# A change to a kernel

A Trainium2 kernel in raw Bass. Each change is traced through the code before it is run; then its result is given, and at the end why.

## The inputs

From the reference program:

~~~python
D_MODEL = 1024
BATCH = 1
SEQ = 256
DEPTH = 2
D_MIX = D_MODEL
RET_HEADS = 4
RET_HEAD_DIM = 128
RET_WIDTH = RET_HEADS * RET_HEAD_DIM
RET_CHUNK = 128
GDN_HEADS = 4
GDN_HEAD_DIM = 128
GDN_WIDTH = GDN_HEADS * GDN_HEAD_DIM
GDN_CHUNK = 64
CONV_K = 5
D_FF = 2816
MEM_LEN = 256
XATTN_HEADS = 4
XATTN_HEAD_DIM = D_MODEL // XATTN_HEADS
ROPE_BASE = 10000.0
NORM_EPS = 1e-6
N_SUBLAYERS = 4
IN_COLS = 4 * RET_WIDTH + 4 * GDN_WIDTH + 4 * GDN_HEADS
IN_SPLITS = (RET_WIDTH, 2 * RET_WIDTH, 3 * RET_WIDTH, 4 * RET_WIDTH,
             4 * RET_WIDTH + 3 * GDN_WIDTH, 4 * RET_WIDTH + 4 * GDN_WIDTH,
             4 * RET_WIDTH + 4 * GDN_WIDTH + 2 * GDN_HEADS)
DEPTH_2 = 1
SSM_EXPAND = 2
SSM_D_INNER = SSM_EXPAND * D_MODEL
SSM_HEAD_DIM = 64
SSM_N_HEADS = SSM_D_INNER // SSM_HEAD_DIM
SSM_N_GROUPS = 4
SSM_D_STATE = 128
SSM_CONV = 4
SSM_CHUNK = 128
SSM_CONV_DIM = SSM_D_INNER + 2 * SSM_N_GROUPS * SSM_D_STATE
ATT_HEAD_DIM = 128
ATT_HEADS_PER_GROUP = 4
def setup_inputs(seed=0):
    out = dict(first_inputs(seed))
    for name, value in second_inputs(seed + 1).items():
        if name != "x":
            out[name + "_2"] = value
    return out
def setup_inputs(seed=0):
    import zlib
    import numpy as np
    out = dict(_drawn_inputs(seed))
    spreads = {}
    factors = {'gdn_norm': 3.676,
     'norm_mix_2': 3.123,
     'b_gate_2': 22.393,
     'conv_b_2': 8.0,
     'd_skip_2': 30.528,
     'ssm_norm_2': 5.119,
     'norm_ffn_2': 3.335}
    for name, (base, spread) in spreads.items():
        noise = np.random.default_rng([zlib.crc32(name.encode()), seed]).standard_normal(out[name].shape)
        drawn = base * np.exp(spread * noise) if base else spread * noise
        out[name] = __import__('jax').numpy.asarray(drawn.astype(out[name].dtype))
    for name, factor in factors.items():
        out[name] = (out[name] * factor).astype(out[name].dtype)
    return out
~~~

## The kernel

This version passes the check below. Parts that the changes do not touch are left out, as marked.

~~~python
from contextlib import ExitStack
import numpy as np
import concourse.bass as bass
from concourse import mybir
F32 = mybir.dt.float32
F32R = mybir.dt.float32r
I32 = mybir.dt.int32
AF = mybir.ActivationFunctionType
ALU = mybir.AluOpType
AX = mybir.AxisListType.X
P = 128
SEQ = 256
NT = SEQ // P
D = 1024
KT = D // P
FF = 2816
CH = FF // 256
# ... lines 18 to 24 left out
FFN_UNITS = 3 * CH
# ... lines 26 to 85 left out
    def count(self, name, k=1):
        self.n[name] = self.n.get(name, 0) + k
        return self.n[name]
# ... lines 89 to 92 left out
def build(nc, a, out):
    ctx = ExitStack()
    with ctx:
        def sb(name, shape, dt=F32):
            return ctx.enter_context(nc.sbuf_tensor(name, shape, dt))
        class Sems(dict):
            def __missing__(self, name):
                self[name] = ctx.enter_context(nc.semaphore(name))
                return self[name]
        sems = Sems()
        whi = [sb(f"whi{i}", [P, UNIT], F32R) for i in range(RING)]
        land0 = nc.sbuf_base
        sb("landing", [P, LAND * UNIT])
        raw = [nc.alloc_sbuf_tensor_at(f"raw{i}", [P, UNIT], F32, offset=land0 + 4 * UNIT * i) for i in range(LAND)]
        wlo = [nc.alloc_sbuf_tensor_at(f"wlo{i}", [P, UNIT], F32R, offset=land0 + 4 * UNIT * i) for i in range(LAND)]
        x = sb("x", [P, NT, D])
# ... lines 109 to 114 stand in the diff
        sb("h_region", [P, 2048])
        hT = [nc.alloc_sbuf_tensor_at(("hT_hi", "hT_lo")[i], [P, 4, SEQ], F32R, offset=h_base + 4096 * i) for i in range(2)]
        lowerT = nc.alloc_sbuf_tensor_at("lowerT", [P, 16, P], F32, offset=h_base)
        rows = sb("rows", [P, 3, D])
        cst = sb("cst", [P, C_LEN])
        lvl = sb("lvl", [P, 2 * LEVELS * P], mybir.dt.bfloat16)
        msk4 = sb("msk4", [P, 4, P], mybir.dt.bfloat16)
        small = sb("small", [P, 488])
# ... lines 123 to 129 stand in the diff
        LI = cst[:, C_LI:C_LI + P]
        def view(off, *dims):
            n = int(np.prod(dims))
            v = arena[:, off:off + n]
            if len(dims) == 2:
                return v.rearrange("p (a b) -> p a b", a=dims[0])
            if len(dims) == 3:
                return v.rearrange("p (a b c) -> p a b c", a=dims[0], b=dims[1])
# ... lines 138 to 143 stand in the diff
        ub = view(6192, NT, D)
        tmpn = view(8240, NT, D)
        junk = view(10288, D)
        memx = view(11312, NT, D)
        sq = view(0, 8, 256)
        cout = view(3120, 12, 256)
        rqT = view(6192, 4, 256)
        rkT = view(7216, 4, 256)
# ... lines 152 to 155 left out
        kx = view(11312, KT, 256)
# ... lines 157 to 176 left out
        ab = [hT[i][:, 0, 0:P] for i in range(2)]
        abT = view(2560, SEQ)
        qx = view(0, KT, 256)
# ... lines 180 to 210 left out
        mixed = view(4096, KT, 256)
# ... lines 212 to 220 left out
        wdt = [hT[i][:, 0, :] for i in range(2)]
# ... lines 222 to 228 left out
        block = ctx.enter_context(nc.Block())
        @block.sync
        def _(sp):
# ... lines 232 to 241 left out
            for n in range(3, N_UNITS):
                if n >= LAND:
                    sp.wait_ge(sems["unit_done"], n - LAND + 1)
# ... lines 245 to 250 left out
        def _(pool):
# ... lines 252 to 267 left out
            for n in range(N_UNITS):
                pool.wait_ge(sems["w_hi"], p.count("w_hi"))
                for c in range(0, UNIT, UNIT // 4):
                    k = slice(c, c + UNIT // 4)
                    r = pool.tensor_tensor(wlo[n % LAND][:, k], raw[n % LAND][:, k], whi[n % RING][:, k].bitcast(F32),
                                           ALU.subtract)
                r.then_inc(sems["w_lo"], 1)
                if n - 17 in mix0:
                    pool.wait_ge(sems["unit_done"], n - 1)
# ... lines 277 to 283 left out
        def _(act):
            p = Prog(act)
            state = {"split": 0, "row": 0}
            def fn(o, i, f, **k):
                return act.activation(o, i, f, **k)
            def split(k=1):
                for _ in range(k):
                    n = state["split"]
                    if n >= N_UNITS:
                        return
                    s, b = n % RING, n % LAND
                    act.wait_ge(sems[f"raw_landed{b}"], p.count(f"raw_landed{b}", 16))
                    if n >= RING:
                        act.wait_ge(sems["unit_done"], p.value("unit_done", n - RING + 1))
                    fn(whi[s][:], raw[b][:], AF.Copy).then_inc(sems["w_hi"], 1)
                    state["split"] += 1
            def split_to(u):
                split(max(0, min(u + RING, N_UNITS) - state["split"]))
# ... lines 302 to 324 left out
            def post_root(t, half, last):
                def rows_ready(h):
                    if 2 * t + h < 3:
                        act.wait_ge(sems["rows_done"], p.count("rows_done"))
                    else:
                        act.wait_ge(sems["unit_done"], last + 1)
# ... lines 331 to 342 left out
            def u_hi(t):
                for h in range(2):
                    b = 4 + 2 * t + h
                    act.wait_ge(sems[f"act_bank{b}"], p.count(f"act_bank{b}"))
                    fn(uT[0][:, 4 * h:4 * h + 4, t * P:(t + 1) * P], bank[b][:, :].rearrange("p (a b) -> p a b", a=4), AF.Copy)\
                        .then_inc(sems["u_hi"], 1)
            def boundary(half, last):
# ... lines 350 to 356 left out
                split()
                u_hi(1)
                split()
            def hi_parts(dst, banks):
                for n, b in enumerate(banks):
                    act.wait_ge(sems[f"act_bank{b}"], p.count(f"act_bank{b}"))
                    fn(dst[0][:, 2 * n:2 * n + 2, :], bank[b][:, :].rearrange("p (a b) -> p a b", a=2), AF.Copy)\
                        .then_inc(sems["hi_part"], 1)
            def ffn(u0, memory=False, late=None):
                for c in range(CH):
# ... lines 367 to 387 stand in the diff
                        row()
                    if c == CH - 3 and late:
                        late()
                return u0 + 32
            row()
            act.wait_ge(sems["eps_set"], p.count("eps_set"))
            root_table()
            def rotary_tables():
                act.wait_ge(sems["angle"], p.count("angle"))
# ... lines 397 to 401 left out
                fn(cosT[:, :], cosT[:, :], AF.Copy, scale=-2.0, bias=1.0).then_inc(sems["trig"], 1)
# ... lines 403 to 407 left out
            def memory_hi(t, b0):
                for h in range(2):
                    b = b0 + h
                    act.wait_ge(sems[f"act_bank{b}"], p.count(f"act_bank{b}"))
                    fn(mT[0][:, 4 * h:4 * h + 4, t * P:(t + 1) * P], bank[b][:, :].rearrange("p (a b) -> p a b", a=4), AF.Copy)\
                        .then_inc(sems["mem_hi"], 1)
            for L in range(DEPTH):
                base = L * LAYER_UNITS
                if L == 0:
                    first_root(0)
                    split()
                    u_hi(0)
                    first_root(1)
                    split()
                    u_hi(1)
                    split(2)
# ... lines 424 to 426 left out
                act.dma_start(memx, a["mem"]).then_inc(sems["mem_in"], 16)
# ... lines 428 to 436 left out
                def tok_out(j, b):
                    u = m0 + (j if j < 2 else j + 10)
                    act.wait_ge(sems["unit_done"], u + 1)
                    bv = bank[b][:, :].rearrange("p (a b) -> p a b", a=2)
                    if j < 2:
                        fn(rv[:, :, j * 256:(j + 1) * 256], bv, AF.Copy).then_inc(sems["tok_out"], 1)
                    else:
                        fn(osb[:, :, (j - 2) * 256:(j - 1) * 256], bv, AF.Silu).then_inc(sems["tok_out"], 1)
                    split_to(u + 1)
                act.wait_ge(sems["small_in"], p.count("small_in", 16))
                fn(ab[0], small[:, S_AB:S_AB + P], AF.Copy).then_inc(sems["ab_hi"], 1)
# ... lines 448 to 452 left out
                def conv_out(g):
                    act.wait_ge(sems["conv"], p.count("conv", 2))
                    r = fn(cout[:, 4 * g:4 * g + 4, :], cout[:, 4 * g:4 * g + 4, :], AF.Silu)
# ... lines 456 to 460 left out
                for j in range(6):
                    act.wait_ge(sems["unit_done"], m0 + 2 + j + 1)
# ... lines 463 to 486 left out
                def swap(j):
                    u = m0 + 8 + j
                    act.wait_ge(sems["unit_done"], p.value("unit_done", u + 1))
# ... lines 490 to 492 left out
                    fn(sw[j % 2][0:64], bv[64:128], AF.Copy)
                    fn(sw[j % 2][64:128], bv[0:64], AF.Copy).then_inc(sems["swapped"], 1)
# ... lines 495 to 515 left out
                def memory_out(n):
                    u = m0 + 16 + n
                    b = memory_bank[n]
                    act.wait_ge(sems["unit_done"], p.value("unit_done", u + 1))
                    fn(kx[:, 2 * n:2 * n + 2, :] if n < 4 else vx[n - 4],
                       bank[b][:, :].rearrange("p (a b) -> p a b", a=2), AF.Copy)\
# ... lines 522 to 525 left out
                for l in range(FIRST_LEVEL, LAST_LEVEL + 1):
                    for h in range(HEADS):
                        b = product_bank[h]
                        act.wait_ge(sems[f"act_bank{b}"], p.count(f"act_bank{b}"))
                        fn(DT[h], bank[b][:, :].rearrange("p (a b) -> p a b", a=4), AF.Copy)\
# ... lines 531 to 537 left out
                for j in range(4):
                    b = product_bank[j]
                    act.wait_ge(sems[f"act_bank{b}"], p.count(f"act_bank{b}"))
                    fn((ktok if j < 2 else vtok)[:, j % 2, :], bank[b][:, :], AF.Copy).then_inc(sems[f"act_read{b}"], 1)
# ... lines 542 to 548 left out
                for h in range(HEADS):
                    b = step_bank(1, h)
                    act.wait_ge(sems[f"act_bank{b}"], p.count(f"act_bank{b}"))
                    fn(LM[h][:, 0:2, :], bank[b][:, 0:256].rearrange("p (a b) -> p a b", a=2), AF.Copy)\
# ... lines 553 to 572 left out
                def query_out(h):
                    u = m0 + 28 + h
                    act.wait_ge(sems["unit_done"], p.value("unit_done", u + 1))
                    fn(qx[:, 2 * h:2 * h + 2, :], bank[h][:, :].rearrange("p (a b) -> p a b", a=2), AF.Copy)\
# ... lines 577 to 579 left out
                def exponentials_x(h):
                    act.wait_ge(sems["xmax"], p.count("xmax"))
                    nm = st[:, 12 + 2 * h:14 + 2 * h]
                    fn(nm, nm, AF.Copy, scale=-1.0 / 16)
# ... lines 584 to 593 left out
                def probs_out_x(h):
                    b = (0, 1, 4, 5)[h]
                    act.wait_ge(sems[f"act_bank{b}"], p.count(f"act_bank{b}"))
                    fn(pxT[h % 2], bank[b][:, :].rearrange("p (a b) -> p a b", a=2), AF.Copy)\
                        .then_inc(sems[f"act_read{b}"], 1)
                def head_hi_x(h):
                    act.wait_ge(sems[f"act_bank{4 + h}"], p.count(f"act_bank{4 + h}"))
                    fn(uT[0][:, 2 * h:2 * h + 2, :], bank[4 + h][:, :].rearrange("p (a b) -> p a b", a=2), AF.Copy)\
                        .then_inc(sems["hi_part"], 1)
                split_to(m0 + 28)
                for h in range(2):
                    act.wait_ge(sems["unit_done"], m0 + 28 + h + 1)
                    fn(qtok[h], bank[h][:, :].rearrange("p (a b) -> p a b", a=2), AF.Copy).then_inc(sems["q_tok"], 1)
                split_to(m0 + 30)
                for h in range(2):
                    act.wait_ge(sems[f"act_bank{h}"], p.count(f"act_bank{h}"))
                    fn(qx[:, 2 * h:2 * h + 2, :], bank[h][:, :].rearrange("p (a b) -> p a b", a=2), AF.Copy)\
# ... lines 611 to 648 left out
            fn(wdt[0], small[:, Z_WD:Z_WD + 256], AF.Copy).then_inc(sems["wdt_hi"], 1)
            def conv_in(g, j):
                u = b2 + 5 * g + j + (0 if g else 2)
                act.wait_ge(sems["unit_done"], p.value("unit_done", u + 1))
# ... lines 653 to 658 left out
            def conv_silu(g, part):
                act.wait_ge(sems["conv"], p.count("conv", 1 if part else 2))
                v = cout2[g % 2][:, 4:6, :] if part else cout2[g % 2][:, 0:4, :]
                fn(v, v, AF.Silu).then_inc(sems["conv_silu"], 1)
            def z_out(g, j):
                u = b2 + 5 * g + (3 + j if g else j)
                act.wait_ge(sems["unit_done"], u + 1)
                fn(zg[:, :, j * 256:(j + 1) * 256], half2((z_bank if g else first_z_bank)[j]), AF.Silu)\
# ... lines 667 to 682 left out
            for g in range(SSM_GROUPS):
# ... lines 684 to 691 left out
                for c in range(2):
                    b = (1, 7)[c]
                    act.wait_ge(sems[f"act_bank{b}"], p.count(f"act_bank{b}"))
                    fn(xs[:, c, :], bank[b][:, :], AF.Copy).then_inc(sems["xs_out"], 1)
                if g < SSM_GROUPS - 1:
                    conv_in(g + 1, 0)
                else:
                    act.wait_ge(sems["unit_done"], p.value("unit_done", att0 + 1))
                    split_to(att0 + 1)
                act.wait_ge(sems["act_bank0"], p.count("act_bank0"))
                fn(Ssb, bank[0][:, :], AF.Copy).then_inc(sems["act_read0"], 1)
                for hp in range(4):
                    if hp == 2 and g < SSM_GROUPS - 1:
                        conv_in(g + 1, 1)
                    elif hp == 2:
                        act.wait_ge(sems["unit_done"], p.value("unit_done", att0 + 2))
# ... lines 708 to 713 left out
                else:
                    act.wait_ge(sems["unit_done"], p.value("unit_done", att0 + 3))
# ... lines 716 to 720 left out
            def swap(pr, j):
                u = att0 + 9 * pr + j
                act.wait_ge(sems["unit_done"], p.value("unit_done", u + 1))
# ... lines 724 to 726 left out
                fn(sw2[j % 2][0:64], bv[64:128], AF.Copy)
                fn(sw2[j % 2][64:128], bv[0:64], AF.Copy).then_inc(sems["swapped"], 1)
                split_to(u + 1)
            def value_out(pr, g):
                u = att0 + 9 * pr + 6 + g
                act.wait_ge(sems["unit_done"], p.value("unit_done", u + 1))
                fn(va[:, g], half2((6, 7, 6)[g]), AF.Copy).then_inc(sems["tok_out"], 1)
                split_to(u + 1)
            def gate_out(j):
                u = att0 + 18 + j
                act.wait_ge(sems["unit_done"], p.value("unit_done", u + 1))
# ... lines 738 to 750 left out
            def probs_out():
                for g in range(3):
                    b = (6, 7, 0)[g]
                    act.wait_ge(sems[f"act_bank{b}"], p.count(f"act_bank{b}"))
                    fn(PTb[:, g], half2(b), AF.Copy).then_inc(sems["probs_T"], 1)
            def head_out(pr, hh):
                act.wait_ge(sems["act_bank3"], p.count("act_bank3"))
                fn(hT[0][:, 2 * pr + hh, :], bank[3][:, 0:SEQ], AF.Copy).then_inc(sems["hi_part"], 1)
# ... lines 759 to 792 left out
            for n in range(4):
                act.wait_ge(sems["mixed"], p.count("mixed"))
                fn(uT[0][:, 2 * n:2 * n + 2, :], mixed[:, 2 * n:2 * n + 2, :], AF.Copy).then_inc(sems["hi_part"], 1)
# ... lines 796 to 803 left out
        def _(dve):
# ... lines 805 to 812 left out
            def pre_scale(t, w):
# ... lines 814 to 817 left out
                for h in range(2):
                    c = slice(h * 512, (h + 1) * 512)
                    stt(ub[:, t, c], x[:, t, c], r, w[:, c], ALU.mult, ALU.mult).then_inc(sems["u_ready"], 1)
            def u_lo(t, h):
                b = 4 + 2 * t + h
                dve.wait_ge(sems["u_hi"], p.count("u_hi"))
                o = (slice(None), slice(4 * h, 4 * h + 4), slice(t * P, (t + 1) * P))
                tt(uT[1][o], bank[b][:, :].rearrange("p (a b) -> p a b", a=4), uT[0][o].bitcast(F32), ALU.subtract)\
# ... lines 826 to 836 left out
            def post_add(t, h):
                c = slice(h * 512, (h + 1) * 512)
                stt(x[:, t, c], bank[2 * t + h][:, :], st[:, 46 + t:47 + t], x[:, t, c], ALU.mult, ALU.add)\
                    .then_inc(sems[f"x_part{2 * t + h}"], 1)
            def row_add(t, h, last):
                c = slice(h * 512, (h + 1) * 512)
                if 2 * t + h < 3:
                    dve.wait_ge(sems["rows_done"], p.count("rows_done"))
                else:
                    dve.wait_ge(sems["unit_done"], last + 1)
                tt(x[:, t, c], bank[2 * t + h][:, :], x[:, t, c], ALU.add).then_inc(sems[f"x_part{2 * t + h}"], 1)
# ... lines 848 to 862 left out
                u_lo(1, 1)
                p.skip("rows_done", 3)
            def lo_parts(dst, banks):
                for n, b in enumerate(banks):
                    dve.wait_ge(sems["hi_part"], p.count("hi_part"))
                    k = slice(2 * n, 2 * n + 2)
                    tt(dst[1][:, k, :], bank[b][:, :].rearrange("p (a b) -> p a b", a=2), dst[0][:, k, :].bitcast(F32),
                       ALU.subtract).then_inc(sems[f"dve_read{b}"], 1)
            def ffn(u0, memory=False, tables=None):
# ... lines 872 to 888 stand in the diff
                        tables()
            dve.memset(st[:, 60:61], EPS)
            dve.memset(st[:, 61:62], 4 * EPS)
            dve.memset(st[:, 0:60], 0.0).then_inc(sems["eps_set"], 1)
            def rotary_angles():
                dve.wait_ge(sems["cst_in"], p.count("cst_in", 16))
                dve.wait_ge(sems["pos_in"], p.count("pos_in", 16))
                dve.tensor_copy(turns, posi)
                dve.drain()
                ts(angle, turns, cst[:, C_INV:C_INV + 1], None, ALU.mult)
                dve.drain()
                ts(turns, angle, float(1.0 / TWO_PI), 12582912.0, ALU.mult, ALU.add)
                dve.drain()
                ts(turns, turns, 12582912.0, None, ALU.subtract)
# ... lines 903 to 906 left out
                for c in (c1, c2, c3):
                    stt(angle, turns, -c, angle, ALU.mult, ALU.add)
# ... lines 909 to 922 left out
            def memory_lo(t, b0):
                for h in range(2):
                    o = (slice(None), slice(4 * h, 4 * h + 4), slice(t * P, (t + 1) * P))
                    dve.wait_ge(sems["mem_hi"], p.count("mem_hi"))
                    tt(mT[1][o], bank[b0 + h][:, :].rearrange("p (a b) -> p a b", a=4), mT[0][o].bitcast(F32), ALU.subtract)\
                        .then_inc(sems[f"dve_read{b0 + h}"], 1)
            for L in range(DEPTH):
# ... lines 930 to 949 left out
                tt(ab[1], small[:, S_AB:S_AB + P], ab[0].bitcast(F32), ALU.subtract).then_inc(sems["ab_lo"], 1)
                rel = cst[:, C_REL:C_REL + 512].rearrange("p (a b) -> p a b", a=2)
                for h in range(HEADS):
# ... lines 953 to 955 left out
                    tt(dret[h], dret[h], sw[h % 2], ALU.subtract).then_inc(sems["ret_arg"], 1)
                    dve.drain()
                def convolve(j):
                    dve.wait_ge(sems["center_tap"], p.count("center_tap"))
                    for k in (0, 1, 3, 4):
                        n0, n1 = max(0, 2 - k), min(SEQ, SEQ + 2 - k)
                        for i in range(2):
                            o = cout[:, 2 * j + i, n0:n1]
                            r = stt(o, bank[2 + j][:, i * SEQ + n0 + k - 2:i * SEQ + n1 + k - 2], cv[:, 2 * j + i, k:k + 1], o,
                                    ALU.mult, ALU.add)
# ... lines 966 to 968 left out
                def rotate(j):
# ... lines 970 to 975 left out
                    tt(dst, bv, sw[j % 2], ALU.add).then_inc(sems["rotated"], 1)
# ... lines 977 to 984 left out
                def decay_arg(h):
                    b = (3, 4, 7, 7)[h]
                    dve.wait_ge(sems[f"dve_bank{b}"], p.count(f"dve_bank{b}"))
                    for i in range(4):
                        c, dr = i % 2, i // 2
                        r = ts(DT[h][:, i, :], bank[b][:, i * P:(i + 1) * P], gat[:, c, 24 + 4 * dr + h:25 + 4 * dr + h],
                               0.0, ALU.subtract, ALU.min)
# ... lines 992 to 1008 left out
                def ret_center(t):
# ... lines 1010 to 1012 left out
                    dve.tensor_reduce(m, ot, AX, ALU.add)
                    dve.drain()
                    stt(ot, m[:, :, None].to_broadcast((P, 4, P)), -1.0 / P, ot, ALU.mult, ALU.add)\
# ... lines 1016 to 1025 left out
                tt(gat[:, :, 0:8], abk[:, :, 0:8], dtb, ALU.add)
# ... lines 1027 to 1032 left out
                for j in range(4):
                    dve.wait_ge(sems["l2_scale"], p.count("l2_scale"))
                    k = slice(2 * j, 2 * j + 2)
# ... lines 1036 to 1038 left out
                tt(gat[:, :, 0:8], gat[:, :, 0:8], gat[:, :, 8:16], ALU.add)
                ts(gat[:, :, 16:24], gat[:, :, 16:24], 1.0, None, ALU.add)
# ... lines 1041 to 1050 left out
                tt(gat[:, :, 40:48], bc[:, :, 8:16], gat[:, :, 24:32], ALU.subtract).then_inc(sems["dve_read2"], 1)
# ... lines 1052 to 1069 left out
                for g in range(4):
                    q = slice(32 * g, 32 * g + 32)
# ... lines 1072 to 1078 left out
                for i, v in enumerate((lanes[:, :, 16:32], flipped[:, 0:16, :], flipped[:, 16:32, :])):
                    dve.drain()
                    stt(lane_sum if i < 2 else lane_lower, v, lane[1 + i], lane_sum, ALU.mult, ALU.add)
                for j in range(BASE - 1):
# ... lines 1083 to 1089 left out
                    tt(o, o, w, ALU.subtract)
# ... lines 1091 to 1095 left out
                for g in range(4):
                    q = slice(32 * g, 32 * g + 32)
                    dve.transpose(inverse[0][q, :, q].rearrange("p i (q x) -> p x i q", q=2), lanes[q])
                dve.drain()
                for h in range(HEADS):
                    k = slice(4 * h, 4 * h + 4)
# ... lines 1102 to 1104 left out
                for l in range(FIRST_LEVEL, LAST_LEVEL + 1):
                    for h in range(HEADS):
                        b = update_bank[h]
                        dve.wait_ge(sems[f"dve_bank{b}"], p.count(f"dve_bank{b}"))
                        for dr in range(2):
                            o = blocks(transposed(h, dr), l, 1 - dr)
                            r = tt(o, o, compact(bank[b], dr, l), ALU.subtract)
# ... lines 1112 to 1172 left out
                for h in range(HEADS):
# ... lines 1174 to 1176 left out
                    tt(ov, ov, DT[h][:, 0:2, :], ALU.add).then_inc(sems["gdn_out"], 1)
# ... lines 1178 to 1199 left out
                def head_lo_x(h):
                    dve.wait_ge(sems["hi_part"], p.count("hi_part"))
                    tt(uT[1][:, 2 * h:2 * h + 2, :], bank[4 + h][:, :].rearrange("p (a b) -> p a b", a=2),
                       uT[0][:, 2 * h:2 * h + 2, :].bitcast(F32), ALU.subtract).then_inc(sems[f"dve_read{4 + h}"], 1)
# ... lines 1204 to 1219 left out
            tt(wdt[1], small[:, Z_WD:Z_WD + 256], wdt[0].bitcast(F32), ALU.subtract).then_inc(sems["wdt_lo"], 1)
# ... lines 1221 to 1242 left out
            for g in range(SSM_GROUPS):
                if g == 0:
# ... lines 1245 to 1254 left out
                    tt(gs[:, :, 128:160], bc[:, :, 32:64], gs[:, :, 64:96], ALU.subtract).then_inc(sems["dve_read1"], 1)
# ... lines 1256 to 1301 left out
                for c in range(2):
                    b = (1, 7)[c]
                    dve.wait_ge(sems[f"dve_bank{b}"], p.count(f"dve_bank{b}"))
                    tt(ytmp[:, c, :], bank[b][:, :], ytmp[:, c, :], ALU.add).then_inc(sems[f"dve_read{b}"], 1)
# ... lines 1306 to 1319 left out
            def rotate(pr, j):
# ... lines 1321 to 1326 left out
                tt((qa, ka)[kind][:, g], rt2[j % 2], sw2[j % 2], ALU.add).then_inc(sems["rotated"], 1)
# ... lines 1328 to 1335 left out
            for pr in range(2):
# ... lines 1337 to 1355 left out
                tt(by_pattern(gat[:, :, 24:30]), by_pattern(gat[:, :, 18:24]), M[:, :, None, :].to_broadcast((P, 2, 3, 2)),
                   ALU.subtract).then_inc(sems["lse_rel"], 1)
# ... lines 1358 to 1388 left out
            for c in range(4):
                dve.wait_ge(sems["unit_done"], p.value("unit_done", b2 + 46 + 2 * c + 2))
# ... lines 1391 to 1394 left out
            for half in range(2):
                dve.wait_ge(sems["unit_done"], p.value("unit_done", b2 + 54 + half + 1))
                for n in (2 * half, 2 * half + 1):
# ... lines 1398 to 1400 left out
                    tt(mixed[:, 2 * n:2 * n + 2, :], mixed[:, 2 * n:2 * n + 2, :], mixt, ALU.add).then_inc(sems["mixed"], 1)
                dve.drain()
                for n in (2 * half, 2 * half + 1):
                    dve.wait_ge(sems["hi_part"], p.count("hi_part"))
                    k = slice(2 * n, 2 * n + 2)
                    tt(uT[1][:, k, :], mixed[:, k, :], uT[0][:, k, :].bitcast(F32), ALU.subtract).then_inc(sems["mixed_lo"], 1)
# ... lines 1407 to 1430 left out
        def _(pe):
            p = Prog(pe)
            state = {"unit": 0, "ffn": 0}
# ... lines 1434 to 1444 left out
            def unit():
                n = state["unit"]
                pe.wait_ge(sems["w_lo"], p.count("w_lo"))
                state["unit"] += 1
                return whi[n % RING], wlo[n % LAND]
            def proj_T(b, reader, src, wait=False, between=None):
                if wait:
                    pe.wait_ge(sems[last_reader[b]], p.count(last_reader[b]))
                    del last_reader[b]
                acquire(b, reader)
                w = unit()
                for j in range(2):
                    for k in range(KT):
                        c = slice(k * 256 + j * P, k * 256 + (j + 1) * P)
                        r = mm3(bank[b][:, j * SEQ:(j + 1) * SEQ], (w[0][:, c], w[1][:, c]),
                                (src[0][:, k, :], src[1][:, k, :]), k == 0, k == KT - 1)
                    if between and j == 0:
                        between()
                r.then_inc(sems["unit_done"], 1)
            def proj_tok(b, reader, src):
                acquire(b, reader)
                w = unit()
                for t in range(NT):
                    for k in range(KT):
                        c = slice(k * 256, (k + 1) * 256)
                        tk = slice(t * P, (t + 1) * P)
                        r = mm3(bank[b][:, t * 256:(t + 1) * 256], (src[0][:, k, tk], src[1][:, k, tk]),
                                (w[0][:, c], w[1][:, c]), k == 0, k == KT - 1)
                r.then_inc(sems["unit_done"], 1)
            def half_rows(w, src, k0, t, h, first=False, last=False):
                for k in range(2):
                    c = slice(k * D + h * 512, k * D + (h + 1) * 512)
                    tk = slice(t * P, (t + 1) * P)
# ... lines 1478 to 1480 left out
            def proj_rows(src, k0, first=False):
                w = unit()
# ... lines 1483 to 1487 left out
                r.then_inc(sems["unit_done"], 1)
            def last_rows(src, k0, ready):
                w = [unit()]
                for t in range(NT):
                    for j in range(2):
                        if t == 0:
                            ready[j]()
                            if j:
                                w.append(unit())
# ... lines 1497 to 1500 left out
                        if t == 1 and j == 0:
                            r.then_inc(sems["unit_done"], 1)
                r.then_inc(sems["unit_done"], 1)
# ... lines 1504 to 1512 left out
            def hi_phase(w, b, t, arriving=False, late=False):
                o = bank[b][:, t * SEQ:(t + 1) * SEQ]
                for k in range(KT):
                    if arriving and k % 4 == 0:
                        pe.wait_ge(sems["u_hi"], p.count("u_hi"))
                    c = slice(k * 256, (k + 1) * 256)
# ... lines 1519 to 1522 left out
            def weights_lo_phase(w, b, t):
                o = bank[b][:, t * SEQ:(t + 1) * SEQ]
                pe.wait_ge(sems["w_lo"], p.count("w_lo"))
                for k in range(KT):
                    r = pe.matmul(o, uT[0][:, k, t * P:(t + 1) * P], w[1][:, k * 256:(k + 1) * 256], start=False, stop=k == KT - 1)
            def lo_phase(w, b, t, arriving=False, late=False):
                o = bank[b][:, t * SEQ:(t + 1) * SEQ]
                for k in range(KT):
# ... lines 1531 to 1534 left out
                    c = slice(k * 256, (k + 1) * 256)
                    r = pe.matmul(o, uT[1][:, k, t * P:(t + 1) * P], w[0][:, c], start=False,
                                  stop=k == KT - 1 and not late)
                return r
            def first_pair(banks, readers):
                a, b = banks
                u_transposes(0)
                if state["unit"] == 0:
                    wa, wb = (whi[0], wlo[0]), (whi[1], wlo[1])
                    state["unit"] = 2
# ... lines 1545 to 1553 left out
                else:
                    wa = unit()
                    acquire(a, readers[0])
                    hi_phase(wa, a, 0, True)
                    wb = unit()
# ... lines 1559 to 1565 left out
                lo_phase(wa, a, 1, True).then_inc(sems["unit_done"], 1)
                lo_phase(wb, b, 1).then_inc(sems["unit_done"], 1)
# ... lines 1568 to 1578 left out
            def split_ready(banks=(4, 5, 6, 7)):
                for b in banks:
                    pe.wait_ge(sems[f"dve_read{b}"], p.count(f"dve_read{b}"))
                    del last_reader[b]
            def memory_transposes(t, b0):
                pe.wait_ge(sems["mem_u"], p.count("mem_u"))
                for h in range(2):
                    last_reader[b0 + h] = f"dve_read{b0 + h}"
                    for k in range(4):
# ... lines 1588 to 1593 stand in the diff
                def h_ready():
                    pe.wait_ge(sems["h_lo"], p.count("h_lo"))
                def first_h():
                    pe.wait_ge(sems["ff_product"], n * CH + 1)
                    for j in range(2):
                        for t in range(NT):
                            r = pe.transpose(bank[0][:, j * SEQ + t * P:j * SEQ + (t + 1) * P],
                                             h0[:, t * SEQ + j * P:t * SEQ + (j + 1) * P], ident)
                    r.then_inc(sems["act_bank0"], 1)
# ... lines 1603 to 1614 stand in the diff
                            for b in (0, 1):
                                last_reader.pop(b, None)
                        proj_rows(hT, 2 - 2 * q, c == 1)
                q = (CH - 1) % 2
                last_rows(hT, (2 - 2 * q, 2 * q), (h_ready, h_ready))
            def part_ready(b):
                pe.wait_ge(sems[f"dve_read{b}"], p.count(f"dve_read{b}"))
                del last_reader[b]
            pe.wait_ge(sems["ident_in"], 16)
            for L in range(DEPTH):
# ... lines 1625 to 1628 left out
                for j in range(2):
                    proj_T(2 + j, "conv", uT)
                pe.wait_ge(sems["ab_lo"], p.count("ab_lo"))
                acquire(0, "dve")
                for k in range(KT):
                    c = slice(k * 16, (k + 1) * 16)
                    r = mm3(bank[0][0:16, 0:SEQ], (ab[0][:, c], ab[1][:, c]), (uT[0][:, k, :], uT[1][:, k, :]),
                            k == 0, k == KT - 1)
                r.then_inc(sems["dve_bank0"], 1)
                for j in range(2, 4):
                    proj_T(2 + j, "conv", uT)
# ... lines 1640 to 1643 left out
                for j in range(4, 6):
                    proj_T(2 + j, "conv", uT)
# ... lines 1646 to 1679 left out
                def key_products(h):
                    b = (5, 2)[h % 2]
                    acquire(b, "dve")
                    for i in range(4):
                        c = i % 2
                        ck = slice(c * P, (c + 1) * P)
# ... lines 1686 to 1688 left out
                proj_T(0, "rotated", uT)
                proj_T(1, "rotated", uT)
# ... lines 1691 to 1700 left out
                proj_T(6, "rotated", uT)
# ... lines 1702 to 1704 left out
                proj_T(7, "rotated", uT)
# ... lines 1706 to 1726 left out
                def memory_half(n):
                    v, half = n // 2, n % 2
                    b = memory_bank[v]
                    if half == 0:
                        acquire(b, "act")
                        unit()
                    n_unit = state["unit"] - 1
                    w = whi[n_unit % RING], wlo[n_unit % LAND]
                    for k in range(KT):
                        if v < 4:
                            c = slice(k * 256 + half * P, k * 256 + (half + 1) * P)
                            r = mm3(bank[b][:, half * SEQ:(half + 1) * SEQ], (w[0][:, c], w[1][:, c]),
                                    (mT[0][:, k, :], mT[1][:, k, :]), k == 0, k == KT - 1)
                        else:
                            c = slice(k * 256, (k + 1) * 256)
                            tk = slice(half * P, (half + 1) * P)
                            r = mm3(bank[b][:, half * 256:(half + 1) * 256], (mT[0][:, k, tk], mT[1][:, k, tk]),
                                    (w[0][:, c], w[1][:, c]), k == 0, k == KT - 1)
                    if half == 1:
                        r.then_inc(sems["unit_done"], 1)
# ... lines 1747 to 1792 left out
                for h in range(HEADS):
                    hc = slice(h * P, (h + 1) * P)
# ... lines 1795 to 1811 left out
                for h in range(HEADS):
# ... lines 1813 to 1816 left out
                    for q in range(2):
                        for dr in range(2):
                            cB = slice((1 - dr) * P, (2 - dr) * P)
# ... lines 1820 to 2047 left out
            for c in range(4):
                for half in range(2):
# ... lines 2050 to 2061 left out
                    r.then_inc(sems["unit_done"], 1)
            for half in range(2):
# ... lines 2064 to 2072 left out
                r.then_inc(sems["unit_done"], 1)
# ... lines 2074 to 2184 left out
~~~

## The check

Each version is built for the chip and then run in the instruction-level simulator with its race detector on. The run must end, and the outputs must be finite and agree with the reference within bounds. A version can fail by a data race, a semaphore race, a deadlock, NaN or inf, wrong values, a read of memory that it has not written, or a refusal by the build. The simulator fills memory that was never written with NaN and refuses most reads of bytes that still belong to an earlier tile.

## Change 1, to the kernel above

~~~diff
--- before.py
+++ after.py
@@ -109,6 +109,7 @@
         u_base = nc.sbuf_base
         sb("u_region", [P, 4096])
         uT = [nc.alloc_sbuf_tensor_at(("uT_hi", "uT_lo")[i], [P, KT, SEQ], F32R, offset=u_base + 8192 * i) for i in range(2)]
+        uT_pair = nc.alloc_sbuf_tensor_at("uT_pair", [P, 2, KT, SEQ], F32R, offset=u_base)
         inverse = [nc.alloc_sbuf_tensor_at(f"inverse{i}", [P, 16, P], F32, offset=u_base + 8192 * i) for i in range(2)]
         mT = [sb("memT_hi", [P, KT, SEQ], F32R), sb("memT_lo", [P, KT, SEQ], F32R)]
         h_base = nc.sbuf_base
@@ -123,7 +124,11 @@
         st = sb("st", [P, 64])
         A = 15616
         arena = sb("arena", [P, A])
-        bank = [ctx.enter_context(nc.psum_tensor(f"bank{i}", [P, 512], F32)) for i in range(8)]
+        bank = [ctx.enter_context(nc.psum_tensor(f"bank{i}", [P, 512], F32)) for i in range(4)]
+        gate_up = [ctx.enter_context(nc.psum_tensor(n, [P, 2, 512], F32)) for n in ("gate_banks", "up_banks")]
+        bank += [gate_up[i // 2][:, i % 2, :] for i in range(4)]
+        left = [g[:, :, 0:SEQ] for g in gate_up]
+        right = [g[:, :, SEQ:2 * SEQ] for g in gate_up]
         ident = cst[:, C_IDENT:C_IDENT + P]
         ones = cst[:, C_ONES:C_ONES + P]
         UI = cst[:, C_UI:C_UI + P]
@@ -138,6 +143,8 @@
             return v
         sg = [view(0 + 512 * i, 512) for i in range(2)]
         h0 = view(1024, 512)
+        sg2 = [v.rearrange("p (a b) -> p a b", a=2) for v in sg]
+        gate_r, up_r = view(2048, 2, SEQ), view(2560, 2, SEQ)
         posi = view(13360, 256).bitcast(I32)
         turns, angle = view(13616, 256), view(13872, 256)
         lvl_f32 = view(14128, 2 * LEVELS * P)
@@ -367,21 +374,28 @@
                     q = c % 2
                     g = u0 + (3 * c - 1 if c else 0)
                     act.wait_ge(sems["unit_done"], g + 1)
-                    fn(sg[q], bank[4 + 2 * q if c else 0][:, :], AF.Silu).then_inc(sems["silu_gate"], 1)
+                    if 0 < c < CH - 1:
+                        fn(gate_r, right[0], AF.Copy).then_inc(sems["gate_right"], 1)
+                        split()
+                        act.wait_ge(sems["gate_sum"], p.count("gate_sum"))
+                        fn(sg[q], sg[q], AF.Silu).then_inc(sems["silu_gate"], 1)
+                        act.wait_ge(sems["unit_done"], g + 2)
+                        fn(up_r, right[1], AF.Copy).then_inc(sems["up_right"], 1)
+                    else:
+                        fn(sg[q], bank[4 if c else 0][:, :], AF.Silu).then_inc(sems["silu_gate"], 1)
                     split()
                     if memory and c in (3, 4):
-                        memory_hi(c - 3, (4, 6)[c - 3])
+                        memory_hi(c - 3, 4)
                     if c:
                         act.wait_ge(sems["ff_product"], p.count("ff_product"))
                     else:
                         p.skip("ff_product")
                         act.wait_ge(sems["act_bank0"], p.count("act_bank0"))
-                    h = bank[5 + 2 * q if c else 0][:, :]
-                    fn(hT[0][:, 2 * q:2 * q + 2, :], h.rearrange("p (a b) -> p a b", a=2), AF.Copy)\
-                        .then_inc(sems["h_hi"], 1)
+                    h = left[1] if 0 < c < CH - 1 else bank[5 if c else 0][:, :].rearrange("p (a b) -> p a b", a=2)
+                    fn(hT[0][:, 2 * q:2 * q + 2, :], h, AF.Copy).then_inc(sems["h_hi"], 1)
                     if c == CH - 1:
                         root_table()
-                    split(2 if 0 < c < CH - 1 else 1)
+                    split()
                     if memory and c == 1:
                         memory_roots()
                     if c == 4 and memory:
@@ -872,17 +886,27 @@
                 for c in range(CH):
                     q = c % 2
                     up = u0 + (3 * c if c else 1)
+                    if 0 < c < CH - 1:
+                        dve.wait_ge(sems["gate_right"], p.count("gate_right"))
+                        tt(sg2[q], left[0], gate_r, ALU.add).then_inc(sems["gate_sum"], 1)
+                        dve.wait_ge(sems["up_right"], p.count("up_right"))
+                        tt(left[1], left[1], up_r, ALU.add)
+                        dve.drain()
+                        dve.wait_ge(sems["silu_gate"], p.count("silu_gate"))
+                        h = left[1]
+                        tt(h, sg2[q], h, ALU.mult).then_inc(sems["ff_product"], 1)
+                    else:
+                        dve.wait_ge(sems["silu_gate"], p.count("silu_gate"))
+                        dve.wait_ge(sems["unit_done"], up + 1)
+                        up_b = bank[5 if c else 1][:, :]
+                        tt(up_b if c else h0, sg[q], up_b, ALU.mult).then_inc(sems["ff_product"], 1)
+                        h = (up_b if c else bank[0][:, :]).rearrange("p (a b) -> p a b", a=2)
+                    dve.drain()
                     if memory and c in (3, 4):
-                        memory_lo(c - 3, (4, 6)[c - 3])
-                    dve.wait_ge(sems["silu_gate"], p.count("silu_gate"))
-                    dve.wait_ge(sems["unit_done"], up + 1)
-                    up_b = bank[5 + 2 * q if c else 1][:, :]
-                    tt(up_b if c else h0, sg[q], up_b, ALU.mult).then_inc(sems["ff_product"], 1)
-                    dve.drain()
+                        memory_lo(c - 3, 4)
                     dve.wait_ge(sems["h_hi"], p.count("h_hi"))
-                    h = up_b if c else bank[0][:, :]
-                    tt(hT[1][:, 2 * q:2 * q + 2, :], h.rearrange("p (a b) -> p a b", a=2),
-                       hT[0][:, 2 * q:2 * q + 2, :].bitcast(F32), ALU.subtract).then_inc(sems["h_lo"], 1)
+                    tt(hT[1][:, 2 * q:2 * q + 2, :], h, hT[0][:, 2 * q:2 * q + 2, :].bitcast(F32), ALU.subtract)\
+                        .then_inc(sems["h_lo"], 1)
                     if memory and c == 1:
                         memory_scale()
                     if c == 4 and tables:
@@ -1588,6 +1612,17 @@
                         f = (4 * h + k) * P
                         r = pe.transpose(bank[b0 + h][:, k * P:(k + 1) * P], ub[:, t, f:f + P], ident)
                     r.then_inc(sems[f"act_bank{b0 + h}"], 1)
+            def proj_wide(b, between=None):
+                w = unit()
+                for j in range(2):
+                    o = bank[b + j]
+                    for k in range(KT):
+                        c = slice(k * 256 + j * P, k * 256 + (j + 1) * P)
+                        pe.matmul(o, w[0][:, c], uT_pair[:, :, k, :], start=k == 0, stop=False)
+                        r = pe.matmul(o[:, 0:SEQ], w[1][:, c], uT[0][:, k, :], start=False, stop=k == KT - 1)
+                    if between and j == 0:
+                        between()
+                r.then_inc(sems["unit_done"], 1)
             def ffn(memory=False):
                 n = state["ffn"]
                 state["ffn"] += 1
@@ -1603,12 +1638,22 @@
                 first_pair((0, 1), (None, None))
                 for c in range(1, CH):
                     q = c % 2
-                    mem = memory and c in (3, 4)
-                    proj_T(4 + 2 * q, None, uT, memory and c in (4, 5), first_h if c == 1 else None)
-                    if mem:
-                        pe.wait_ge(sems["h_lo"], n * CH + c)
-                        memory_transposes(c - 3, (4, 6)[c - 3])
-                    proj_T(5 + 2 * q, None, uT, wait=memory and c in (4, 5))
+                    if memory and c in (4, 5):
+                        part_ready(4)
+                        part_ready(5)
+                    elif c > 1:
+                        pe.wait_ge(sems["gate_sum"], p.count("gate_sum"))
+                    if c < CH - 1:
+                        proj_wide(4, first_h if c == 1 else None)
+                        if c > 1:
+                            pe.wait_ge(sems["h_lo"], n * CH + c)
+                        proj_wide(6)
+                    else:
+                        proj_T(4, None, uT)
+                        proj_T(5, None, uT)
+                    if memory and c in (3, 4):
+                        pe.wait_ge(sems["gate_sum"], p.count("gate_sum"))
+                        memory_transposes(c - 3, 4)
                     if c < CH - 1:
                         h_ready()
                         if c == 1:
~~~

### Trace

1. Hunks in order.
 - Hunk 1: new name `uT_pair`, [P, 2, KT, SEQ] F32R at `u_base`, over `uT_hi`/`uT_lo`.
 - Hunk 2: PSUM becomes four one-bank tensors plus `gate_banks` and `up_banks` ([P, 2, 512] each); `bank[4..7]` are slices of these. `left`/`right` are the column halves.
 - Hunk 3: `sg2` views of `sg`; `gate_r` at arena 2048..2559, `up_r` at 2560..3071.
 - Hunk 4 (ACT ffn): for c = 1..9, copies of the right halves, in-place Silu, semaphores `gate_right`, `gate_sum`, `up_right`; memory banks now 4,5 for both tokens.
 - Hunk 5 (DVE ffn): sums, product, lower part; `memory_lo` moved after the product.
 - Hunk 6: `proj_wide`. Hunk 7: the PE loop with new waits.

2. Layout of `uT_pair`. One half is KT·SEQ·4 = 8·256·4 = 8192 bytes, equal to the offset of `uT[1]`. `uT_pair[:, 0, k, :]` is `uT[0][:, k, :]` and index 1 is `uT[1][:, k, :]`, both F32R. Who writes those bytes before the first wide read at c=1? ACT `u_hi` and DVE `u_lo`. `first_pair` ends with lo phases that already consume `uT[1]` for both t, the last one `lo_phase(wb, b, 1)`. The waits are in omitted lines, but those matmuls read the same bytes earlier on the same queue. No new exposure.

3. PSUM space. Four banks of 2 KiB plus two tensors of 4 KiB is 16 KiB, exactly the 8 banks. If the allocation is in order, `bank[4..7]` are banks 4..7. Each `bank[b + j]` slice is 512 fp32, one bank.

4. Arithmetic of `proj_wide(4)`. For j=0, k=0: `pe.matmul(o, w[0][:, c], uT_pair[:, :, 0, :], start=True, stop=False)` writes 512 columns: left hi·hi, right whi·ulo. Then `o[:, 0:SEQ]` with w[1] and uT[0], start=False, adds to the left. At k=7 the same without start. Left + right = whi·uhi + wlo·uhi + whi·ulo, the three products that `mm3` receives. Could a start wipe another group? The Trainium skill's PSUM page says a first matmul clears the written bits of the whole 2 KiB bank; j=0 and j=1 are different banks, and each has one start at k=0 covering all 512 columns. Closed. The output is 512 columns, the one-bank maximum, and the moving operand is 512, also the maximum.

5. The right half never receives stop=True. Does that spoil the read? The same page says the last flag acts like no flag, and synchronised reads of partial sums are allowed. The values are complete. Whether the builder objects to a 2-D output [P,512] beside a moving operand [P,2,256] is not shown; element counts agree, 512 and 512. This stays a small residual risk.

6. Shapes on DVE and ACT. `left[0]` is [P,2,256] with step 512 between banks; `gate_r`, `sg2[q]`, `up_r` are [P,2,256]. Reads and fp32 writes running into the next bank of the same partition are measured as working on VectorE and ScalarE. `tt(sg2[q], left[0], gate_r)` has one PSUM input, `tt(left[1], left[1], up_r)` one, `tt(h, sg2[q], h)` one, and the last subtract one. The limit of one PSUM tensor input on VectorE is kept. Element order j·256+token in `sg` matches the old bank layout, and `hT[..][:, 2q:2q+2, :]` takes it directly.

7. Unit numbers. First pair: u0, u0+1. c=1: gate u0+2, up u0+3, rows u0+4. In general the gate is 3c−1, up 3c, rows 3c+1. ACT waits `g + 1` for the gate, `g + 2` for up: right. c=10: gate u0+29, up u0+30, last rows u0+31 and u0+32, total 33 = `FFN_UNITS`.

8. Trip c=1. ACT: `unit_done` ≥ g+1, copy right[0], `gate_right`=1. DVE: waits 1, writes `sg2[1]`, `gate_sum`=1. ACT: Silu in place, `silu_gate`=2 (c=0 gave 1), waits up, copies right[1], `up_right`=1. DVE: adds in place, drains, waits `silu_gate` 2, product, `ff_product`=2, drains, waits `h_hi` 2, subtract, `h_lo`=2. Can c=0 block this? ACT c=0 needs `act_bank0` from `first_h`, which PE issues inside gate c=1 after `ff_product` ≥ n·11+1 from DVE c=0. No cycle.

9. PE counts for `gate_sum`, non-memory: c=2 waits 1, ..., c=10 waits 9; nine sums per ffn (c=1..9). Memory: c=2 waits 1, c=3 waits 2, then 3 before the transposes; c=4 uses `part_ready`, then waits 4; c=5 uses `part_ready` and skips; c=6 waits 5, which is c=5's sum; c=10 waits 9. Both ffn kinds end at 9, so the counts carry over. ACT also counts 9; `gate_right` and `up_right` are 9 each.

10. Bank reuse. Gate banks 4,5 at c: readers were ACT's copy (before `gate_right`) and DVE's sum, finished at `gate_sum`. Up banks 6,7 at c>1: `pe.wait_ge(sems["h_lo"], n * CH + c)` means c=0..c−1 have finished, so both ACT's hi copy and DVE's subtract are past. At c=10 bank 5 holds up and bank 4 the gate; the `gate_sum` wait 9 frees both. At c=1, banks 4..7 held the u transposes; the lo phases of `first_pair` rely on DVE having read all four. ACT and DVE meeting in one bank: `left[0]` is read after `gate_right`, `left[1]` after `up_right`, the hi copy after `ff_product`, the subtract after `h_hi`. No pair is simultaneous.

11. Memory at c=3. PE: up done, `gate_sum` 3, transposes to 4,5, incrementing `act_bank4`, `act_bank5`. ACT reaches `memory_hi(0, 4)` after `up_right`; it waits on these and copies. DVE finishes the product without it, then `memory_lo` waits `mem_hi` and increments `dve_read4/5`. PE c=4 `part_ready(4)`, `(5)` consume these. c=4 repeats, with c=5 consuming. Do the `last_reader` deletions match? Each `memory_transposes` sets keys 4 and 5 and each `part_ready` deletes one. Yes. Could PE c=4 gate need something held behind ACT? ACT c=3 needs only PE work already issued. No deadlock. `memory_scale` runs in DVE c=1, before these.

12. SBUF reuse. `gate_r` is rewritten by ACT at c+1 after its own wait for `gate_sum` c. `up_r` is rewritten after ACT's `ff_product` wait, which follows the DVE add. `sg[q]` written by DVE at c: the Silu of c−2 was seen through `silu_gate`, and the product is DVE's own with a drain behind it. At c=10 ACT writes `sg[0]`, last read by product 8, already awaited. Printed arena neighbours: `h0` ends at 1536, `cout` begins at 3120, `ub` at 6192; `abT` at 2560 overlaps `up_r` but belongs to the gate projection outside ffn. Views in omitted lines cannot be compared.

13. hT halves: ACT at c overwrites the half of c−2, read by rows in PE trip c−1, a unit before gate c. `unit_done` ≥ g+1 covers it.

14. Splits. Middle trips keep three, c=0 and c=10 two. The first follows the gate as before; the second now follows `unit_done` ≥ g+2, and the third `ff_product`. None asks for a later unit than before, so weights cannot run dry in a cycle. RING's value is not shown, but the conditions are no stricter.

15. Weighing. Counts, bank reuse and arithmetic close. The riskiest new access is PE's overwrite of up banks 6,7 one trip later, closed by `pe.wait_ge(sems["h_lo"], n * CH + c)`. Remaining doubt: builder treatment of the 2-D/3-D matmul and the unstopped right half, plus unseen arena views. The forecast is a pass.

Verdict before the run: it passes the check (chance of passing: 85 in 100).

### Result

The version read memory that it had not written, or went out of bounds.

~~~text
RuntimeError: Attempt to read data for sbuf tensor uT_pair_61 (id: 25) accessed memory that's potentially conflicting with
  - uT_hi_59 (line 111, 
~~~

## Trying a fix

The message reports a read through `uT_pair` of bytes that conflict with `uT_hi`, from line 111, where `uT` is allocated; it is cut after that number, so another conflicting tensor may follow. The 61, 59 and id 25 only label tensors. ACT fills `uT[0]` in `u_hi` and DVE fills `uT[1]` in `u_lo`. `proj_wide` is then the first to read `uT_pair[:, :, k, :]`, and nothing ever writes through `uT_pair`. Step 2 proved equal addresses and earlier writes, but the simulator also tracks which tensor the bytes belong to. The added allocation on line 112 set this off. Writers and wide reads need one tensor, so `uT_pair` must be the allocation and `uT` its two slices. Mending that place covers every writer, printed or not. The new PSUM slices and the arena views already share one tensor each.

~~~diff
--- before.py
+++ after.py
@@ -109,6 +109,6 @@
         u_base = nc.sbuf_base
         sb("u_region", [P, 4096])
-        uT = [nc.alloc_sbuf_tensor_at(("uT_hi", "uT_lo")[i], [P, KT, SEQ], F32R, offset=u_base + 8192 * i) for i in range(2)]
         uT_pair = nc.alloc_sbuf_tensor_at("uT_pair", [P, 2, KT, SEQ], F32R, offset=u_base)
+        uT = [uT_pair[:, i, :, :] for i in range(2)]
         inverse = [nc.alloc_sbuf_tensor_at(f"inverse{i}", [P, 16, P], F32, offset=u_base + 8192 * i) for i in range(2)]
         mT = [sb("memT_hi", [P, KT, SEQ], F32R), sb("memT_lo", [P, KT, SEQ], F32R)]
~~~

Every write through `uT[0]` or `uT[1]` now belongs to `uT_pair`, so the wide read meets its own tensor. Offsets and the space total stay the same, and `inverse` still takes the bytes by writing them. The slices are access patterns, as the new `bank[4]` to `bank[7]` are; a left-out use needing a tensor handle would break. The unstopped right half, semaphore counts and unseen arena views could still hide a second fault. Chance of passing: 76 in 100.

The patched version passed the check.

The run confirms that one allocation with two slices passes the check; the patched version was not run on a chip. The addresses, instructions and waits stay the same, so the patch quiets the ownership check and changes no data movement. It gives up no part of the change. The try's statement that `inverse` still takes the bytes by writing them rests partly on left-out lines.

## Why change 1 failed

The deciding rule comes from the stated check: most reads are refused while their bytes belong to another tensor, even at the right address and in the right order. Before the change, the printed reads of the activations, among them those in the `proj_T(..., uT)` calls, `weights_lo_phase` and `lo_phase`, went through `uT`, the name that wrote them. By the code's arithmetic the failing version reads the intended bytes, and on the printed evidence only this ownership rule is broken. It was not run on a chip.

The trace in hindsight. Step 2 went wrong. It showed that the addresses agree, asked who writes the bytes, and closed on the order of earlier matmuls with "No new exposure". It never asked under which tensor name the bytes had been written, although the check as stated refuses "most reads of bytes that still belong to an earlier tile" and the diff shows a separate `alloc_sbuf_tensor_at` call for `uT_pair`.

Step 15 repeated the miss by ranking the reuse of banks 6 and 7 as the riskiest new access. On a recount, the 33 units, the nine `gate_sum` increments per ffn and the split counts hold. The patched version keeps all of them and passes.

To carry over. When a change adds an overlapping `alloc_sbuf_tensor_at` handle to read existing data in a new shape, check that those bytes were last written through that same tensor; for most reads, equal addresses and correct ordering do not satisfy this simulator, while views sliced from one allocation do, as long as no other tensor has written the bytes since.
